# A change to a kernel

A Trainium2 kernel in Tile. Each change is traced through the code before it is run; then its result is given, and at the end why.

## The inputs

From the reference program:

~~~python
D_MODEL = 1024
BATCH = 1
SEQ = 1024
DEPTH = 1
EPS = 1e-6
SSD_HEAD_DIM = 64
D_SSD = D_MODEL
SSD_HEADS = D_SSD // SSD_HEAD_DIM
SSD_GROUPS = 2
SSD_STATE = 128
CONV_K = 4
SSD_CHUNK = 128
CONV_CH = D_SSD + 2 * SSD_GROUPS * SSD_STATE
ATTN_HEAD_DIM = 64
D_ATTN = D_MODEL
ATTN_Q_HEADS = D_ATTN // ATTN_HEAD_DIM
ATTN_KV_HEADS = 2
Q_PER_KV = ATTN_Q_HEADS // ATTN_KV_HEADS
D_KV = ATTN_KV_HEADS * ATTN_HEAD_DIM
WINDOW = 128
ATTN_SCALE = ATTN_HEAD_DIM ** -0.5
D_MIX = D_SSD + D_ATTN
SPLITS = (D_SSD,
          D_SSD + CONV_CH,
          D_SSD + CONV_CH + SSD_HEADS,
          D_SSD + CONV_CH + SSD_HEADS + D_ATTN,
          D_SSD + CONV_CH + SSD_HEADS + D_ATTN + D_KV)
IN_DIM = D_SSD + CONV_CH + SSD_HEADS + D_ATTN + 2 * D_KV
MOE_GROUPS = 8
EXPERTS_PER_GROUP = 8
N_EXPERTS = MOE_GROUPS * EXPERTS_PER_GROUP
TOP_K = 2
D_FF_EXPERT = D_MODEL // 2
MOE_BLOCK = 128
kernel_name = "hymba_ssd_swa_sink_hmoe_block"
_drawn_inputs = setup_inputs
def setup_inputs(seed: int = 0) -> dict:
    key = jax.random.key(seed)
    ks = jax.random.split(key, 20)
    f32 = jnp.float32
    nrm = lambda k, shp, sc: jax.random.normal(k, shp, f32) * sc
    dt0 = jnp.exp(jax.random.uniform(ks[5], (DEPTH, SSD_HEADS), f32)
                  * (math.log(0.1) - math.log(1e-3)) + math.log(1e-3))
    return {
        "x": nrm(ks[0], (BATCH, SEQ, D_MODEL), 1.0),
        "norm_mix": 1.0 + nrm(ks[1], (DEPTH, D_MODEL), 0.02),
        "w_in": nrm(ks[2], (DEPTH, D_MODEL, IN_DIM), D_MODEL ** -0.5),
        "conv_w": nrm(ks[3], (DEPTH, CONV_K, CONV_CH), CONV_K ** -0.5),
        "conv_b": nrm(ks[4], (DEPTH, CONV_CH), 0.02),
        "dt_bias": dt0 + jnp.log(-jnp.expm1(-dt0)),
        "a_log": jnp.log(jax.random.uniform(ks[6], (DEPTH, SSD_HEADS), f32, 1.0, 16.0)),
        "d_skip": 1.0 + nrm(ks[7], (DEPTH, SSD_HEADS), 0.02),
        "ssd_norm": 1.0 + nrm(ks[8], (DEPTH, D_SSD), 0.02),
        "attn_sinks": nrm(ks[9], (DEPTH, ATTN_Q_HEADS), 0.5),
        "attn_norm": 1.0 + nrm(ks[10], (DEPTH, D_ATTN), 0.02),
        "w_out": nrm(ks[11], (DEPTH, D_MIX, D_MODEL), D_MIX ** -0.5),
        "norm_ffn": 1.0 + nrm(ks[12], (DEPTH, D_MODEL), 0.02),
        "w_router_group": nrm(ks[13], (DEPTH, D_MODEL, MOE_GROUPS), D_MODEL ** -0.5),
        "w_router_expert": nrm(ks[14], (DEPTH, D_MODEL, N_EXPERTS), D_MODEL ** -0.5),
        "w_gate": nrm(ks[15], (DEPTH, N_EXPERTS, D_MODEL, D_FF_EXPERT), D_MODEL ** -0.5),
        "w_up": nrm(ks[16], (DEPTH, N_EXPERTS, D_MODEL, D_FF_EXPERT), D_MODEL ** -0.5),
        "w_down": nrm(ks[17], (DEPTH, N_EXPERTS, D_FF_EXPERT, D_MODEL), D_FF_EXPERT ** -0.5),
        "norm_final": 1.0 + nrm(ks[18], (D_MODEL,), 0.02),
    }
def setup_inputs(seed=0):
    import zlib
    import numpy as np
    out = dict(_drawn_inputs(seed))
    spreads = {}
    factors = {'conv_b': 2.998,
     'd_skip': 5.121,
     'ssd_norm': 3.961,
     'attn_sinks': 6.396,
     'attn_norm': 3.609,
     'norm_ffn': 3.287,
     'norm_final': 2.905}
    for name, (base, spread) in spreads.items():
        noise = np.random.default_rng([zlib.crc32(name.encode()), seed]).standard_normal(out[name].shape)
        drawn = base * np.exp(spread * noise) if base else spread * noise
        out[name] = __import__('jax').numpy.asarray(drawn.astype(out[name].dtype))
    for name, factor in factors.items():
        out[name] = (out[name] * factor).astype(out[name].dtype)
    return out
~~~

## The kernel

This version passes the check below. Parts that the changes do not touch are left out, as marked.

~~~python
from contextlib import ExitStack
import concourse.bass as bass
import concourse.tile as tile
from concourse import mybir
from concourse.bass import ds
from concourse.masks import make_identity
F32 = mybir.dt.float32
F32R = mybir.dt.float32r
BF16 = mybir.dt.bfloat16
I32 = mybir.dt.int32
AF = mybir.ActivationFunctionType
OP = mybir.AluOpType
AX = mybir.AxisListType
PSUM = bass.MemoryType.PSUM
DRAM = bass.MemoryType.DRAM
EPS = 1e-6
D = 1024
SEQ = 1024
HALF = 512
NCH = 4
HEADS = 16
PAIRS = 8
GROUPS = 8
EPG = 8
NEXP = 64
FF = 512
SLOTS = 64
GCAP = 192
ROWS = (128, GCAP - 128)
# ... lines 30 to 38 left out
ORDER = [(2 * n + e, i) for n in range(NEXP // 2) for i in range(6) for e in range(2)]
ROOM = (None,) * 9 + (8, 9, 3, 1, 2, 0, 10, 4, 5, 6, 7) + (None,) * 1
class Block:
    def __init__(self, ctx, tc, a, out):
        self.ctx, self.tc, self.nc, self.a, self.out = ctx, tc, tc.nc, a, out
    def constants(self):
# ... lines 45 to 58 left out
        self.before = per.tile([128, 128], BF16, name="before")
# ... lines 60 to 94 left out
        self.first = per.tile([128, 8, 2], F32, name="first")
# ... lines 96 to 99 left out
        self.recs_ov = dram.tile([NOV * SLOTS, REC], F32, name="recs_ov")
        self.acs_d = [dram.tile([64, 128], F32, name=f"acs_d{i}") for i in range(2)]
    def constants_late(self):
# ... lines 103 to 108 left out
        n = NOV * SLOTS // 128
# ... lines 110 to 114 left out
    def rsqrt(self, out, ss, n):
        nc = self.nc
        nc.vector.tensor_scalar(out, ss, 1.0 / n, EPS, op0=OP.mult, op1=OP.add)
        nc.scalar.activation(out, out, AF.Sqrt)
        nc.vector.reciprocal(out, out)
    def half_unit(self, src):
# ... lines 121 to 126 left out
        nc.gpsimd.tensor_tensor(lo, raw, hi.bitcast(F32), op=OP.subtract)
        return hi, lo
    def pe(self, mm):
        return self.tc.keep_in_program_order(mm)
    def pieces_ahead(self, sources, n=2):
        ready = []
        for src in sources:
            ready.append(self.half_unit(src))
            if len(ready) > n:
                yield ready.pop(0)
        yield from ready
    def mm_steps(self, ps, w, acts, first, last):
        h, l = w
        nk = len(acts)
        for k in range(nk):
            for part in range(2):
                self.pe(self.nc.tensor.matmul(ps, h[:, k, :], acts[k][:, part, :],
                                              start=first and k == part == 0, stop=False))
                yield
        for k in range(nk):
            self.pe(self.nc.tensor.matmul(ps, l[:, k, :], acts[k][:, 0, :], start=False,
                                          stop=last and k == nk - 1))
            yield
    def mm(self, ps, w, acts, first, last):
        h, l = w
        nk = len(acts)
        for k in range(nk):
            self.nc.tensor.matmul(ps, h[:, k, :], acts[k][:, 0, :], start=first and k == 0, stop=False)
# ... lines 155 to 159 left out
        return self.act.tile([128, 2, 2, HALF], F32R, name="slot", tag=f"s{n}", bufs=1)
    def split_scaled(self, t, u, gain):
        nc = self.nc
        nc.scalar.activation(t[:, 0, :], u, AF.Copy, scale=gain)
        nc.vector.scalar_tensor_tensor(t[:, 1, :], u, gain, t[:, 0, :].bitcast(F32),
                                       op0=OP.mult, op1=OP.subtract)
# ... lines 166 to 181 left out
    def norm_split(self, k, eng):
        t = self.xn[k]
        self.nc.scalar.activation(t[:, 0, :], self.x[k], AF.Copy)
        eng.tensor_tensor(t[:, 1, :], self.x[k], t[:, 0, :].bitcast(F32), op=OP.subtract)
    def norm_row(self):
        out = {}
        steps = self.scale_steps(self.squares, D, "row0", out, 0)
        next(steps)
        yield
        next(steps)
        self.row = out[0]
        yield
    def start_in(self):
# ... lines 195 to 205 left out
        for k, t in enumerate(self.xg):
# ... lines 207 to 212 left out
        for k, t in enumerate(self.xg):
            nc.vector.scalar_tensor_tensor(t[:, 1, :], self.x[k], self.col(C_GMIX, k),
                                           t[:, 0, :].bitcast(F32), op0=OP.mult, op1=OP.subtract)
        self.raw_ps = self.proj_first(0)
    def projections(self, units, x, out):
        ready = self.pieces_ahead([self.a["w_in"][u, j] for u in units for j in range(2)])
        for u in units:
            ps = self.ps_a.tile([128, HALF], F32, name="acc")
            for j in range(2):
                steps = self.mm_steps(ps, next(ready), x[4 * j:4 * j + 4], j == 0, j == 1)
                for n, _ in enumerate(steps):
                    if j == 1 and n == 11:
                        out(u, ps)
                    yield
    def proj_first(self, u):
        ps = self.ps_a.tile([128, HALF], F32, name="acc")
        todo = [(i, k, 0) for k in range(8) for i in range(2)] + [(0, k, 1) for k in range(8)]
        for n, (i, k, lo) in enumerate(todo):
# ... lines 231 to 233 left out
    def keep_warm(self, pool, n):
        ps = pool.tile([128, 128], F32, name="warm", tag="t" if pool is not self.ps_m else "m")
        for _ in range(n):
            self.tc.keep_in_program_order(
                self.nc.tensor.matmul(ps, self.ident, self.ident, start=True, stop=True))
# ... lines 239 to 259 left out
    def prepare_ssd(self, hf):
        nc = self.nc
        fp = self.fp
        ps = self.ps_a.tile([128, HALF], F32, name="acc")
# ... lines 264 to 274 left out
        nc.scalar.activation(dtT, ps if hf else dtT, AF.Identity, bias=self.prm[:, C_DTB:C_DTB + 1])
        yield
        pt = self.ps_m.tile([128, 64], F32, name="m")
# ... lines 278 to 305 left out
        yield
        pc = self.ps_m.tile([128, 64], F32, name="m")
# ... lines 308 to 313 left out
        pe = self.ps_m.tile([128, 64], F32, name="m")
# ... lines 315 to 319 left out
        nc.vector.tensor_tensor(dte, pe, acs, op=OP.subtract)
        nc.scalar.activation(dte, dte, AF.Exp)
        yield
        pr = self.ps_m.tile([64, 128], F32, name="m")
        self.pe(nc.tensor.transpose(pr, byhead.rearrange("p h c -> p (h c)"), self.ident))
        rows = fp.tile([64, 128], F32, name="rows", bufs=1)
        nc.vector.tensor_copy(rows, pr)
        nc.scalar.dma_start(self.acs_d[hf], rows)
    def prepare_bc(self):
# ... lines 329 to 331 left out
        for g in range(2):
            pb = self.ps_m.tile([128, NCH, 128], F32, name="m")
            for c in range(NCH):
                cs = slice(c * 128, (c + 1) * 128)
# ... lines 336 to 338 left out
            pt = self.ps_m.tile([128, NCH, 128], F32, name="m")
# ... lines 340 to 342 left out
            yield
    def ssd_rows(self, hf, i):
# ... lines 345 to 348 left out
        for h in range(2):
# ... lines 350 to 352 left out
            if h == 0:
                yield
# ... lines 355 to 358 left out
        yield
        for h, t in enumerate(seg):
            for c in range(NCH):
                self.pe(nc.vector.tensor_scalar(t[:, c, :], t[:, c, :],
                                                self.acs[:, c, 2 * i + h:2 * i + h + 1], 0.0,
                                                op0=OP.subtract, op1=OP.min))
# ... lines 365 to 368 left out
        yield
    def ssd_pair(self, i, xs, zs):
        nc, fp = self.nc, self.fp
        g = i // 4
        px = self.ps_m.tile([128, NCH, 128], F32, name="m")
# ... lines 374 to 376 left out
        hs = slice(2 * i, 2 * i + 2)
# ... lines 378 to 384 left out
        yield
        pst = self.ps_m.tile([128, NCH, 128], F32, name="m")
# ... lines 387 to 394 left out
        yield
        seg, erow = self.decays
        po = self.ps_m.tile([128, NCH, 128], F32, name="m")
# ... lines 398 to 400 left out
        pd = self.ps_m.tile([128, NCH, 128], F32, name="m")
# ... lines 402 to 412 left out
        yield
    def add_square(self, acc, u, first, eng=None):
        nc = self.nc
        if first:
# ... lines 417 to 421 left out
    def scale_row(self, acc, n, name, columns=False):
        row = self.wp.tile([128, HALF], F32, name=name, bufs=1)
        ps = self.ps_m.tile([128, HALF], F32, name="m")
# ... lines 425 to 435 left out
        pr = self.ps_m.tile([128, NCH, 128], F32, name="m")
        for c in range(NCH):
            self.nc.tensor.matmul(pr[:, c, :], r[:, c:c + 1].to_broadcast([128, 128]), self.ident,
                                  start=True, stop=True)
        self.nc.scalar.activation(row, pr.rearrange("p c l -> p (c l)"), AF.Copy)
        return row
    def scale_steps(self, acc, n, name, rows, key):
        nc = self.nc
        row = self.wp.tile([128, HALF], F32, name=name, bufs=1)
        ps = self.ps_m.tile([128, HALF], F32, name="m")
# ... lines 446 to 451 left out
        yield
        pr = self.ps_m.tile([128, NCH, 128], F32, name="m")
        for c in range(NCH):
            self.pe(nc.tensor.matmul(pr[:, c, :], r[:, c:c + 1].to_broadcast([128, 128]), self.ident,
                                     start=True, stop=True))
        nc.scalar.activation(row, pr.rearrange("p c l -> p (c l)"), AF.Copy)
        rows[key] = row
        yield
    def attention_pair(self, hf, i, q):
# ... lines 461 to 464 left out
        for bp in range(2):
            S = [self.ps_s.tile([128, 2, 256], F32, name="s") for _ in range(2)]
            bs = slice(2 * bp, 2 * bp + 2)
            for b in range(2):
                blk = 2 * bp + b
                for h in range(2):
                    hp = slice(64 * h, 64 * h + 64)
                    qs, ks = slice(blk * 128, blk * 128 + 128), slice(blk * 128, blk * 128 + 256)
# ... lines 473 to 481 left out
            if bp == 0:
                yield
        m = fp.tile([128, 2, NCH], F32, name="amin", bufs=1)
        nc.vector.tensor_reduce(m, T, axis=AX.X, op=OP.min)
# ... lines 486 to 491 left out
        for bp in range(2):
            bs = slice(2 * bp, 2 * bp + 2)
            nc.gpsimd.tensor_tensor(T[:, :, bs, 0:128], T[:, :, bs, 0:128],
                                    den[:, :, bs, None].to_broadcast([128, 2, 2, 128]), op=OP.mult)
        yield
        o = None
        for bp in range(2):
            pt = self.ps_m.tile([128, 4, 128], F32, name="m")
# ... lines 500 to 506 left out
            yield
            if bp == 0:
                o = self.ps_m.tile([128, NCH, 128], F32, name="m")
            for b in range(2):
                blk = 2 * bp + b
                head = hf == 0 and blk == 0
                for h in range(2):
                    hp = slice(64 * h, 64 * h + 64)
# ... lines 515 to 519 left out
            if bp == 0:
                yield
        self.o = o
        yield
# ... lines 524 to 535 left out
    def mixer(self, hf):
# ... lines 537 to 540 left out
        att, ssd, rows = [], [], {}
        slots = SLOT[hf]
        self.mix = (ssd, att, rows)
# ... lines 544 to 552 left out
        def out(u, ps):
# ... lines 554 to 562 left out
            elif u < 6:
                j = u - 2
                t = fp.tile([128, HALF], F32, name=f"bc{j}", bufs=1)
# ... lines 566 to 590 left out
        def values():
            pt = self.ps_m.tile([128, NCH, 128], F32, name="m")
# ... lines 593 to 595 left out
            nc.vector.tensor_tensor(self.vd, self.v[:, 1:, :], self.v[:, 0:NCH, :], op=OP.subtract)
# ... lines 597 to 615 left out
        def play(stream, length, events):
            at = 0
            for place, what in events:
                while at < place and next(stream, self) is not self:
                    at += 1
                what()
            while at < length and next(stream, self) is not self:
# ... lines 623 to 625 left out
        first = 24 * (len(units) - 24)
        at = lambda u: 24 * (u - units[0])
        prep, bc = self.prepare_ssd(hf), self.prepare_bc()
        dec = {}
        step = lambda g: (lambda: next(g, None))
        def load(i):
            dec[i] = self.ssd_rows(hf, i)
            next(dec[i])
        early = 92 if hf == 0 else 4
        A = {}
        def scores(i):
            A[i] = self.attention_pair(hf, i, q[i])
            next(A[i])
# ... lines 639 to 645 left out
        events += [(at(6) + 26, step(bc)), (at(6) + 32, step(bc)), (early + 70, lambda: load(0)),
                   (early + 71, lambda: next(dec[0]))]
        events += [(at(7) + 10, lambda: scores(0)), (at(7) + 22, lambda: next(A[0]))]
        play(stream, first + 72, sorted(events, key=lambda e: e[0]))
        G = {}
        for i in range(PAIRS):
            def heads(i=i):
                G[i] = self.ssd_pair(i, xs[i], zs[i])
                next(G[i])
            def scanned(i=i):
                next(G[i])
                gated(i, self.u, self.col(C_GSSD, i))
            def summed(i=i):
                next(A[i])
                attended(i, self.o.rearrange("p c l -> p (c l)"))
            events = [(10, step(A[i])), (18, step(A[i])), (20, step(A[i])), (21, lambda i=i: next(dec[i])),
                      (28, summed), (30, heads), (42, lambda i=i: next(G[i])), (62, scanned)]
            if i + 1 < PAIRS:
                events += [(34, lambda i=i: scores(i + 1)), (46, lambda i=i: next(A[i + 1])),
                           (50, lambda i=i: load(i + 1)), (66, lambda i=i: next(dec[i + 1]))]
                if i == 4:
                    first_row = self.scale_steps(self.gsq0, 512, "row0", rows, 0)
                    events += [(26, step(first_row)), (44, step(first_row))]
                length = 72
            else:
                last = [self.scale_steps(asq, D, "row2", rows, 2)]
                events += [(48, step(last[0])), (60, step(last[0])),
                           (94, lambda: last.append(self.scale_steps(self.gsq, 512, "row1", rows, 1))),
                           (94, lambda: next(last[1]))]
                events.append((2, self.split_6))
                stream = self.out_part = self.project_out(hf)
                length = 96
            play(stream, length, sorted(events, key=lambda e: e[0]))
            if i + 1 == PAIRS:
                self.last_row = last[1]
            if i == 3:
                self.gsq0 = self.gsq
    def project_out(self, hf):
        nc, wp = self.nc, self.wp
        ssd, att, rows = self.mix
# ... lines 686 to 692 stand in the diff
        ready = self.pieces_ahead([self.a["w_out"][m, 0] for m in range(8)] +
# ... lines 694 to 699 stand in the diff
                                         start=m == 0 and c == 0, stop=m == 7, skip_group_check=True))
            pt = self.ps_m.tile([128, NCH, 128], F32, name="m")
            for c in range(NCH):
                self.pe(nc.tensor.transpose(pt[:, c, :], o[:, c * 128:(c + 1) * 128], self.ident))
            hq = hqt[:, m // 2 % 2, m % 2, :].rearrange("p (c l) -> p c l", l=128)
            if m == 7:
                nc.scalar.activation(hq, pt, AF.Copy)
            else:
                nc.vector.tensor_copy(hq, pt)
            for c in range(NCH):
                junk = wp.tile([128, 128], F32, name="junk", bufs=1)
                nc.scalar.activation(junk, pt[:, c, :], AF.Square, accum_out=ss[:, c, m:m + 1])
            dst = self.hbuf[sl, m * 128:(m + 1) * 128].rearrange("(c p) d -> p c d", p=128)
            nc.scalar.dma_start(dst, hq)
        row = None
        for part in (0, 2, 1):
            if part == 2:
                yield self
# ... lines 718 to 721 left out
            if part == 1 and hf == 0:
                self.norm_rooms(1)
            for m in range(8):
                if part == 2 and m == 1:
                    next(self.last_row)
                ps = self.ps_a.tile([128, HALF], F32, name="acc")
                if part == 0:
                    yield from self.mm_steps(ps, next(ready), ssd[:4], True, True)
                elif part == 1:
                    for n, _ in enumerate(self.mm_steps(ps, next(ready), ssd[4:], True, True)):
                        if n == 7 and m:
                            out_of(m - 1)
                else:
                    for j in range(2):
                        for _ in self.mm_steps(ps, next(ready), att[4 * j:4 * j + 4], j == 0, j == 1):
                            pass
                o = ot[m // 4][:, m // 2 % 2, m % 2, :]
                if part == 0:
                    nc.sync.dma_start(o, xs[m, :, sl])
                if part == 1:
                    t = self.tp.tile([128, HALF], F32, name="otmp", tag="sq", bufs=2)
                else:
                    t = hqt[:, m // 2 % 2, m % 2, :]
                with self.tc.high_priority():
                    nc.vector.tensor_tensor(t, ps, rows[part], op=OP.mult)
# ... lines 747 to 754 stand in the diff
                            self.add_square(self.squares, self.x[k], k == 0, nc.gpsimd)
                    if m == 4:
                        row = self.norm_row()
                        next(row)
                    if m == 5:
                        next(row)
                    if m > 4:
                        for k in range(*{5: (0, 3), 6: (3, 6), 7: (6, 8)}[m]):
                            self.norm_scale(k)
                elif part == 1:
                    self.norm_split(m, nc.gpsimd)
        out_of(7)
        if hf == 1:
            self.prefetch(3, 0)
        steps = self.route(hf, lg, ss)
        next(steps)
        if hf == 0:
            self.finish_route = lambda: next(steps, None)
# ... lines 773 to 779 stand in the diff
            next(steps, None)
    def route(self, hf, lg, ss):
        nc, wp = self.nc, self.wp
        def t3(name, n):
            return wp.tile([128, NCH, n], F32, name=name, bufs=1)
        def bc(x, n):
            return x.to_broadcast([128, NCH, n])
        def first_max(x, one, top):
            nc.vector.tensor_reduce(top, x, axis=AX.X, op=OP.max)
            c = t3("fm", 8)
            nc.vector.tensor_tensor(c, x, bc(top, 8), op=OP.is_equal)
            nc.vector.tensor_tensor(c, c, self.down8[:, None, :].to_broadcast([128, NCH, 8]), op=OP.mult)
            idx = t3("fi", 1)
            nc.vector.tensor_reduce(idx, c, axis=AX.X, op=OP.max)
            nc.vector.tensor_tensor(one, self.down8[:, None, :].to_broadcast([128, NCH, 8]), bc(idx, 8),
                                    op=OP.is_equal)
            return idx
        def own_group(dst, x64):
# ... lines 798 to 800 left out
            nc.vector.tensor_reduce(dst, w.rearrange("p c g e -> p c e g"), axis=AX.X, op=OP.add)
        half = slice(NCH * hf, NCH * hf + NCH)
        rec = self.rec[:, half, :]
        Lg, Le = lg[:, :, 0:8], lg[:, :, 8:72]
        oneg, topg = t3("oneg", 8), t3("topg", 1)
        lin, one1, one2 = t3("lin", 8), t3("one1", 8), t3("one2", 8)
        v1, v2 = t3("v1", 1), t3("v2", 1)
        loc = t3("loc", 8)
        A = self.member[hf]
        with self.tc.high_priority():
            gi = first_max(Lg, oneg, topg)
            own_group(lin, Le)
            first_max(lin, one1, v1)
            nc.vector.scalar_tensor_tensor(lin, one1, NEG, lin, op0=OP.mult, op1=OP.add)
            first_max(lin, one2, v2)
            nc.vector.tensor_tensor(loc, one1, one2, op=OP.add)
            nc.vector.tensor_tensor(A[:, :, 0:64].rearrange("p c (g e) -> p c g e", g=8),
                                    oneg[:, :, :, None].to_broadcast([128, NCH, 8, 8]),
                                    loc[:, :, None, :].to_broadcast([128, NCH, 8, 8]), op=OP.mult)
            nc.vector.tensor_copy(A[:, :, 64:72], oneg)
        yield
        rk = self.ps_m.tile([128, NCH, 72], F32, name="m")
        for c in range(NCH * hf):
            self.pe(nc.tensor.matmul(rk, self.ones_b,
                                     self.member[0][:, c, None, :].to_broadcast([128, NCH, 72]),
                                     start=c == 0, stop=False, skip_group_check=True))
        self.pe(nc.tensor.matmul(rk, self.before, A, start=hf == 0, stop=False, skip_group_check=True))
        for c in range(NCH - 1):
            self.pe(nc.tensor.matmul(rk[:, c + 1:, :], self.ones_b,
# ... lines 830 to 841 stand in the diff
            nc.vector.tensor_tensor(g2, rk[:, :, 64:72], oneg, op=OP.mult)
            nc.vector.tensor_reduce(rg, g2, axis=AX.X, op=OP.add)
            nc.vector.tensor_reduce(bad, pos, axis=AX.X, op=OP.max)
            nc.vector.tensor_scalar(bad, bad, float(SLOTS) + 0.5, None, op0=OP.is_ge)
            nc.vector.scalar_tensor_tensor(bad, rg, float(GCAP) - 0.5, bad, op0=OP.is_ge, op1=OP.max)
            one0 = t3("one0", 1)
            nc.vector.scalar_tensor_tensor(one0, bad, 0.5, oneg[:, :, 0:1], op0=OP.is_lt, op1=OP.mult)
            nc.vector.tensor_tensor(self.first[:, half, :], pos[:, :, 0:2], bc(one0, 2), op=OP.mult)
        if hf == 1:
            yield
# ... lines 852 to 867 stand in the diff
        nc.vector.reciprocal(v1, v1)
        nc.vector.tensor_tensor(v1, v1, pg, op=OP.mult)
        nc.vector.tensor_tensor(v2, v2, v1, op=OP.mult)
        gate = rec[:, :, 11:19]
        nc.vector.tensor_tensor(gate, one1, bc(v1, 8), op=OP.mult)
        nc.vector.tensor_tensor(g2, one2, bc(v2, 8), op=OP.mult)
        nc.vector.tensor_tensor(gate, gate, g2, op=OP.add)
        nc.vector.tensor_tensor(self.over[:, half, :], oneg, bc(bad, 8), op=OP.mult)
    def run(self):
        tc, ctx = self.tc, self.ctx
        self.per = ctx.enter_context(tc.tile_pool(name="per", bufs=1))
        self.act = ctx.enter_context(tc.tile_pool(name="actp", bufs=1, side="right"))
        dense = ExitStack()
        self.wp = dense.enter_context(tc.tile_pool(name="wp", bufs=1, side="right"))
        self.ps_a = dense.enter_context(tc.tile_pool(name="ps_a", bufs=2, space=PSUM))
        self.ps_s = dense.enter_context(tc.tile_pool(name="ps_s", bufs=2, space=PSUM))
        self.ps_m = dense.enter_context(tc.tile_pool(name="ps_m", bufs=4, space=PSUM))
        front = ExitStack()
        self.fp = front.enter_context(tc.tile_pool(name="front", bufs=1))
# ... lines 887 to 890 left out
        self.nw, self.chunks = 0, []
        self.mixer(0)
        self.tp = self.fp
        for _ in self.out_part:
            pass
# ... lines 896 to 898 left out
        self.tp = dense.enter_context(tc.tile_pool(name="late", bufs=1, side="right"))
        for _ in self.out_part:
            pass
# ... lines 902 to 905 left out
    def load(self, e, i, queue=None):
        n = self.nw % len(ROOM)
        self.nw += 1
        if ROOM[n] is None:
            pool = self.wl if n < 9 else self.mp
            t = pool.tile([128, 2048], F32, name="wt", tag=f"wt{n}", bufs=1)
        else:
            t = self.act.tile([128, 2048], F32, name="wt", tag=f"s{ROOM[n]}", bufs=1)
        name, h = ("w_gate", "w_up", "w_down")[i // 2], i % 2
        src = self.a[name][e]
        if len(src.shape) == 3:
            src = src.rearrange("o d f -> (o d) f")
        if name == "w_down":
            src = src.rearrange("(j p a) n -> j p (a n)", j=2, a=2)[h]
        else:
            src = src.rearrange("(p k) f -> p (k f)", k=8)[:, 2048 * h:2048 * h + 2048]
        queue = queue or self.nc.sync
        self.tc.keep_in_program_order(queue.dma_start(t, src))
        self.chunks.append(t)
    def prefetch(self, part, m):
        have = {0: 0, 2: m, 1: 9 + m // 2, 3: len(ROOM) - 3}[part]
        while len(self.chunks) < have:
            self.load(*ORDER[self.nw], self.nc.sync)
    def weights(self, e, i):
        while len(self.chunks) < 2:
            self.load(e, 2 * i + len(self.chunks))
        a, b = self.chunks.pop(0), self.chunks.pop(0)
        return [t.rearrange("p (a n) -> p a n", a=2 if i == 2 else 4) for t in (a, b)]
    def record_sums(self, pool, tag, ps, g, t, q, halves):
        nc, n = self.nc, ROWS[t]
        for half in halves:
            at = self.place[:, NCH * half:NCH * half + NCH]
            if g or t:
                at = pool.tile([128, NCH], F32, name="at", bufs=4)
                nc.vector.tensor_scalar(at, self.place[:, NCH * half:NCH * half + NCH],
                                        -float(g * GCAP + 128 * t), None, op0=OP.add)
            oh = pool.tile([128, NCH, n], F32, name=f"roh{t}", tag=tag or f"roh{t}", bufs=2 if tag == "xe" else 1)
            nc.vector.tensor_tensor(oh, self.iota[:, None, :n].to_broadcast([128, NCH, n]),
                                    at[:, :, None].to_broadcast([128, NCH, n]), op=OP.is_equal)
            yield
            for c in range(NCH):
                self.tc.keep_in_program_order(
# ... lines 948 to 961 stand in the diff
    def records_ahead(self):
# ... lines 963 to 976 stand in the diff
        rt = mp.tile([128, 2, REC], F32, name="rt", bufs=3)
        idx = mp.tile([128, 2], I32, name="idx", bufs=3)
        for t, n in enumerate(ROWS):
            q = slice(0, n)
            yield from self.record_sums(mp, "xe" if t and not g else "ye", ps, g, t, q, (0, 1) if g else (1,))
            base = self.void[q, t, :] if g else self.ahead[q, t, :]
            with self.tc.high_priority():
# ... lines 984 to 995 stand in the diff
            for _ in o:
                pass
    def slots(self, n):
        nc, mp = self.nc, self.mp
        g, pr = divmod(n, 4)
        rt = self.recs[g][0]
        oh = mp.tile([128, 2, 2, SLOTS], F32, name="oh", bufs=1)
        for t, rows in enumerate(ROWS):
            q, shape = slice(0, rows), [rows, 2, SLOTS]
            nc.vector.tensor_tensor(oh[q, t], self.iota[q, None, :SLOTS].to_broadcast(shape),
                                    rt[q, t, 3 + 2 * pr:5 + 2 * pr, None].to_broadcast(shape), op=OP.is_equal)
        return n, rt, oh
    def slot_infos(self, n, rt, oh):
        nc, mp = self.nc, self.mp
        pr = n % 4
        ps = self.ps_t.tile([128, REC], F32, name="t")
        for t, rows in enumerate(ROWS):
            q = slice(0, rows)
            self.pe(nc.tensor.matmul(ps, oh[q, t].rearrange("p e s -> p (e s)"), rt[q, t, :],
# ... lines 1015 to 1020 left out
        for e in range(2):
            own = slice(SLOTS * e, SLOTS * e + SLOTS)
            c = 11 + 2 * pr + e
            nc.vector.tensor_scalar(info[own, 2:3], ps[own, c:c + 1], 2.0, None, op0=OP.mult)
        GT = mp.tile([128, GCAP], F32, name="GT", bufs=2)
        nc.vector.tensor_scalar(GT, self.rowno, info[:, 0:1], 0.5, op0=OP.is_equal, op1=OP.mult)
        return idx, info, GT
    def gather(self, n, idx):
        self.nc.gpsimd.indirect_dma_start(
            out=self.xg[n % 2], out_offset=None, in_=self.hbuf,
            in_offset=bass.IndirectOffsetOnAxis(ap=idx, axis=0),
            bounds_check=SEQ - 1, oob_is_err=False)
    def channels(self, n, xe, k4):
        nc = self.nc
        ps = self.ps_t.tile([128, 4, 2 * SLOTS], F32, name="t")
# ... lines 1036 to 1038 left out
        nc.vector.tensor_tensor(xe[:, k4:k4 + 4, :], ps,
                                self.prm[:, C_GFFN + k4:C_GFFN + k4 + 4, None]
                                .to_broadcast([128, 4, 2 * SLOTS]), op=OP.mult)
    def xe_tile(self):
        return self.mp.tile([128, 8, 2 * SLOTS], F32, name="xe", bufs=2)
    def piece(self, a):
        if not self.chunks:
            self.load(*ORDER[self.nw])
# ... lines 1047 to 1050 left out
    def pair_in(self, xe, ps):
        for h in range(2):
            w = [self.piece(4) for _ in range(2)]
            for k in range(4):
                for e in range(2):
                    self.pe(self.nc.tensor.matmul(
                        ps[64 * e:64 * e + 64, :], xe[:, 4 * h + k, SLOTS * e:SLOTS * e + SLOTS],
                        w[e][:, k, :], start=h == k == 0, stop=h == 1 and k == 3))
                yield
# ... lines 1060 to 1063 left out
    def hidden(self, sh, pu, info):
        nc = self.nc
        hid = sh[:, 1].rearrange("q (c p) -> q c p", c=4)
        for j in range(2):
            cols = slice(256 * j, 256 * j + 256)
            nc.vector.scalar_tensor_tensor(hid[:, 2 * j:2 * j + 2, :],
                                           pu[:, cols].rearrange("q (p a) -> q a p", a=2), info[:, 1:2],
# ... lines 1071 to 1073 left out
    def hidden_rows(self, hid):
        nc = self.nc
        pt = self.ps_t.tile([128, 4, 128], F32, name="t")
# ... lines 1077 to 1082 left out
    def pair_out(self, n, hT, info):
        nc, mp = self.nc, self.mp
        ps = [self.bank() for _ in range(2)]
        for j in range(2):
            w = [self.piece(2) for _ in range(2)]
            for a in range(2):
                for half in range(2):
                    for e in range(2):
                        self.pe(nc.tensor.matmul(ps[half][64 * e:64 * e + 64, :],
                                                 hT[:, 2 * j + a, 64 * e:64 * e + 64],
                                                 w[e][:, a, 512 * half:512 * half + 512],
                                                 start=j == a == 0, stop=j == a == 1))
        y = mp.tile([128, D], F32, name="ye", tag="ye", bufs=1)
        for half, o in enumerate(self.halves(self.xg[n % 2])):
            v = lambda t: t.rearrange("q (p k) -> q p k", k=8)
            nc.vector.scalar_tensor_tensor(v(y[:, 512 * half:512 * half + 512]), v(ps[half]), info[:, 2:3], o,
                                           op0=OP.mult, op1=OP.add)
# ... lines 1100 to 1107 stand in the diff
    def finish(self, n, acc):
        g = n // 4
        last = g + 1 == GROUPS
        for t, rows in enumerate(ROWS):
            done = self.mp.tile([128, D], F32, name="done", tag="xe" if t else "ye", bufs=2 if t else 1)
            self.finish_rows([o.rearrange("q (p k) -> q p k", k=8) for o in acc[t]],
                             self.recs[g][1][:rows, t:t + 1], slice(0, rows), done,
                             self.mp.tile([128, 512], F32, name="junk", bufs=1), last)
    def expert_hidden(self, x, wg, wu):
        nc, mp = self.nc, self.mp
        pg = self.ps_g.tile([128, 2, 256], F32, name="g")
        for w, half in ((wg, 0), (wu, 1)):
            for k in range(8):
                for j in range(2):
                    nc.tensor.matmul(pg[64 * j:64 * j + 64, half, :], x[:, k, :],
# ... lines 1123 to 1128 left out
        pt = self.ps_t.tile([128, 2, 2, SLOTS], F32, name="t")
        for a in range(2):
            nc.tensor.transpose(pt[:, a].rearrange("p j s -> p (j s)"), hid[:, a, :], self.ident)
        hT = mp.tile([128, 2, 2, SLOTS], F32, name="hTe", bufs=2)
        nc.vector.tensor_copy(hT, pt)
        return hT
    def expert_out(self, hT, wd):
        pd = self.ps_d.tile([128, 512], F32, name="d")
        for n in range(4):
            j, a = divmod(n, 2)
            for half in range(2):
                self.nc.tensor.matmul(pd[64 * half:64 * half + 64, :], hT[:, a, j, :],
                                      wd[j][:, a, 512 * half:512 * half + 512], start=n == 0, stop=n == 3)
# ... lines 1142 to 1145 left out
    def scatter(self, dst, idx, src, n, group):
        st = self.nc.gpsimd.indirect_dma_start(
            out=dst, out_offset=bass.IndirectOffsetOnAxis(ap=idx, axis=0), in_=src, in_offset=None,
            bounds_check=n - 1, oob_is_err=False)
        for other in group:
            self.tc.declare_no_dep(st.ins, other.ins, reason="rows of other tokens")
        group.append(st)
    def finish_rows(self, parts, idx, q, y, junk, last):
        nc, mp = self.nc, self.mp
        s = mp.tile([128, 2], F32, name="sfin", bufs=2)
        for h, o in enumerate(parts):
            cols = slice(512 * h, 512 * h + 512)
# ... lines 1158 to 1172 left out
    def experts(self, ctx):
        nc, tc = self.nc, self.tc
        self.mp = ctx.enter_context(tc.tile_pool(name="mp", bufs=1, side="right", reuse_waits="tile"))
        self.ps_t = ctx.enter_context(tc.tile_pool(name="ps_t", bufs=2, space=PSUM))
        self.ps_c = ctx.enter_context(tc.tile_pool(name="ps_c", bufs=1, space=PSUM))
        self.ps_w = ctx.enter_context(tc.tile_pool(name="ps_w", bufs=1, space=PSUM))
        mp = self.mp
        self.xg = [mp.tile([128, D], F32, name=f"xg{i}") for i in range(2)]
        for h in self.xg:
            nc.gpsimd.memset(h, 0.0)
        self.rowno = mp.tile([128, GCAP], F32, name="rowno")
        nc.gpsimd.iota(self.rowno, pattern=[[1, GCAP]], base=0, channel_multiplier=0,
                       allow_small_or_imprecise_dtypes=True)
        self.warm = mp.tile([1, 1], F32, name="warm")
        nc.vector.memset(self.warm, 1.0)
# ... lines 1188 to 1210 stand in the diff
            g, pr = divmod(n, 4)
            if 0 < n < pairs - 1:
                self.gather(n + 1, toks[n + 1][0])
            pg = self.bank()
            gate = self.pair_in(xe, pg)
            if n + 1 == pairs:
# ... lines 1217 to 1223 stand in the diff
            sh = self.gate_act(pg, info)
            pu = self.bank()
            self.weave(self.pair_in(xe, pu), *([self.records(g + 2)] if pr == 1 and g + 2 < GROUPS else []))
            todo = self.slots(n + 2) if n + 2 < pairs else None
            hid = self.hidden(sh, pu, info)
            if n + 1 < pairs:
                xe = self.xe_tile()
                self.channels(n + 1, xe, 0)
            hT = self.hidden_rows(hid)
            if n + 1 < pairs:
                self.channels(n + 1, xe, 4)
            else:
                tc.keep_in_program_order(nc.scalar.activation(self.warm, self.warm, AF.Sqrt))
            if todo:
                toks[n + 2] = self.slot_infos(*todo)
            if before and pr == 0:
                self.finish(*before[:2])
                tc.keep_in_program_order(nc.scalar.activation(self.warm, self.warm, AF.Silu))
            y = self.pair_out(n, hT, info)
            if pr == 0:
                a0, a1, a2 = [self.ps_c.tile([128, 512], F32, name=f"c{i}") for i in range(3)]
                acc = [(a0, a1), (a2[0:64], a2[64:128])]
            if pr == 0 and g == 1:
# ... lines 1247 to 1250 left out
    def overflow_table(self):
        nc, mp = self.nc, self.mp
        def t(name, *n, dt=F32):
            nonlocal used
# ... lines 1255 to 1262 left out
        room = mp.tile([128, 1024], F32, name="room", tag="xe", bufs=2)
# ... lines 1264 to 1270 left out
        rk = self.ps_t.tile([128, 9, 8], F32, name="t")
# ... lines 1272 to 1276 left out
        nc.gpsimd.iota(lim, pattern=[[SLOTS, 16]], base=0, channel_multiplier=0,
# ... lines 1278 to 1283 left out
        nc.vector.tensor_reduce(nb, more, axis=AX.X, op=OP.add)
# ... lines 1285 to 1288 left out
        nc.vector.tensor_scalar(b64, base[:, 0:8], float(SLOTS), None, op0=OP.mult)
# ... lines 1290 to 1294 left out
        nc.vector.tensor_reduce(dst, row, axis=AX.X, op=OP.add)
# ... lines 1296 to 1298 left out
        for c in range(8):
            self.scatter(self.recs_ov, dsti[:, c:c + 1], self.rec[:, c, :], NOV * SLOTS, self.ov_stores)
# ... lines 1301 to 1307 left out
        nc.vector.tensor_reduce(gid, past, axis=AX.X, op=OP.add)
        nc.vector.tensor_copy(self.ovt[:, 0:NOV], gid[0:1, :])
        nc.vector.tensor_copy(self.ovt[:, NOV:NOV + 1], base[0:1, 8:9])
    def overflow(self):
        nc, tc = self.nc, self.tc
        mp = self.mp = self.ctx.enter_context(tc.tile_pool(name="ovp", bufs=1, side="right"))
        self.ps_g = self.ctx.enter_context(tc.tile_pool(name="po_g", bufs=2, space=PSUM))
        self.ps_d = self.ctx.enter_context(tc.tile_pool(name="po_d", bufs=2, space=PSUM))
        self.ps_t = self.ctx.enter_context(tc.tile_pool(name="po_t", bufs=2, space=PSUM))
        blocks = nc.values_load(self.ovt[0:1, NOV:NOV + 1], min_val=0, max_val=NOV)
        with tc.For_i(0, blocks, 1) as i:
# ... lines 1319 to 1322 left out
            nc.sync.dma_start(rt, self.recs_ov[ds(i * SLOTS, SLOTS), :])
# ... lines 1324 to 1327 left out
            nc.gpsimd.indirect_dma_start(
                out=hg, out_offset=None, in_=self.hbuf,
                in_offset=bass.IndirectOffsetOnAxis(ap=idx, axis=0), bounds_check=SEQ - 1, oob_is_err=False)
            tg = mp.tile([64, D], F32, name="otg", bufs=1)
            nc.scalar.activation(tg, hg, AF.Copy, scale=rt[:, 2:3])
            x = mp.tile([128, 8, SLOTS], F32, name="ox", bufs=1)
            for k in range(8):
                pt = self.ps_t.tile([128, SLOTS], F32, name="t")
                nc.tensor.transpose(pt, tg[:, 128 * k:128 * k + 128], self.ident[:64, :64])
                nc.vector.tensor_scalar(x[:, k, :], pt, self.col(C_GFFN, k), None, op0=OP.mult)
            for le in range(EPG):
# ... lines 1339 to 1342 left out
                for half in range(2):
                    nc.scalar.activation(y[:, 512 * half:512 * half + 512], pd[64 * half:64 * half + 64, :],
# ... lines 1345 to 1349 left out
            self.finish_rows(self.halves(hg), idx, slice(0, 64), tg,
# ... lines 1351 to 1354 left out
def host_layout(v):
# ... lines 1356 to 1372 left out
    rows = np.concatenate([np.arange(1024)] + [1024 + pair(i) for i in range(8)])
    wo = w_out[rows].reshape(4, 4, 128, 128, 8).transpose(4, 0, 2, 1, 3)
# ... lines 1375 to 1378 left out
    prm[:, C_DSK:C_DSK + 8] = np.repeat(f("d_skip")[0].reshape(8, 2), 64, axis=1).T
    prm[:, C_GSSD:C_GSSD + 8] = kp(f("ssd_norm")[0])
    prm[:, C_GATT:C_GATT + 8] = kp(f("attn_norm")[0][rows[1024:] - 1024])
# ... lines 1382 to 1386 left out
    w_r = np.concatenate([f("w_router_group")[0], f("w_router_expert")[0]], axis=1)
# ... lines 1388 to 1400 left out
def kernel(**inputs):
    import numpy as np
    import concourse.bacc as bacc
    from concourse.bass_utils import run_bass_kernel_spmd
# ... lines 1405 to 1416 left out
~~~

## The check

Each version is built for the chip and then run in the instruction-level simulator with its race detector on. The run must end, and the outputs must be finite and agree with the reference within bounds. A version can fail by a data race, a semaphore race, a deadlock, NaN or inf, wrong values, a read of memory that it has not written, or a refusal by the build. The simulator fills memory that was never written with NaN and refuses most reads of bytes that still belong to an earlier tile. Tile gives a tile its slot at its first write; tiles of one tag take their slots in the order in which the code first writes them, while other ready work may be reordered; a deadlock over slots is found when the kernel is built.

## Change 1, to the kernel above

~~~diff
--- before.py
+++ after.py
@@ -686,7 +686,7 @@
         slots = SLOT[hf]
         sl = slice(hf * HALF, hf * HALF + HALF)
         xs = self.a["xT"].rearrange("(p m) t -> m p t", m=8)
-        lg = self.ps_s.tile([128, NCH, 72], F32, name="s")
+        lg = None
         ss = wp.tile([128, NCH, 8], F32, name="ss", bufs=1)
         ot = [self.slot(n).bitcast(F32) for n in slots["o"]]
         hqt = self.slot(slots["hq"]).bitcast(F32)
@@ -694,6 +694,9 @@
                                   [self.a["w_out"][m, 2 + j] for m in range(8) for j in range(2)] +
                                   [self.a["w_out"][m, 1] for m in range(8)])
         def out_of(m):
+            nonlocal lg
+            if m == 0:
+                lg = self.ps_s.tile([128, NCH, 72], F32, name="s")
             o = ot[m // 4][:, m // 2 % 2, m % 2, :]
             for c in range(NCH):
                 self.pe(nc.tensor.matmul(lg[:, c, :], o[:, c * 128:(c + 1) * 128], self.wr[:, m, :],
@@ -747,8 +750,12 @@
                 nc.vector.tensor_tensor(o, o, t, op=OP.add)
                 if hf == 1:
                     self.prefetch(part, m)
-                    if part == 1 and m == 4:
-                        self.records_ahead()
+                    if part == 2 and m in (3, 6):
+                        if m == 3:
+                            ahead = self.records_ahead()
+                        next(ahead)
+                    if part == 1 and m == 0:
+                        next(ahead)
                 elif part == 2:
                     if m < 4:
                         for k in (2 * m, 2 * m + 1):
@@ -773,7 +780,8 @@
         else:
             next(steps)
             ps = self.ps_s.tile([128, 1], F32, name="s")
-            self.first_sums(self.tp, 1, ps)
+            for _ in self.first_sums(1, ps):
+                pass
             self.first_idx = self.per.tile([128, 1], I32, name="first_idx")
             with self.tc.high_priority():
                 nc.vector.scalar_tensor_tensor(self.first_idx, ps, FAR, self.ahead_no, op0=OP.add, op1=OP.add)
@@ -830,12 +838,12 @@
                                      A[:, c, None, :].to_broadcast([128, NCH - 1 - c, 72]),
                                      start=False, stop=c == NCH - 2, skip_group_check=True))
         if hf == 1:
-            self.keep_warm(self.ps_m, 4)
+            self.keep_warm(self.ps_m, 5)
         gsel, g2, rg, bad = t3("gsel", 1), t3("g2", 8), t3("rg", 1), t3("bad", 1)
         pos = rec[:, :, 3:11]
-        behind = nc.vector.tensor_scalar(gsel, gi, -float(GCAP), 8.0 * GCAP, op0=OP.mult, op1=OP.add)
+        sel = nc.vector.tensor_scalar(gsel, gi, -float(GCAP), 8.0 * GCAP, op0=OP.mult, op1=OP.add)
         if hf == 1:
-            self.pe(behind)
+            self.pe(sel)
         with self.tc.high_priority():
             own_group(lin, rk[:, :, 0:64])
             nc.vector.scalar_tensor_tensor(pos, lin, 1.0, loc, op0=OP.add, op1=OP.mult)
@@ -852,16 +860,17 @@
         nc.vector.tensor_tensor(rg, gsel, rg, op=OP.add)
         nc.vector.scalar_tensor_tensor(self.place[:, half, None], bad, FAR, rg, op0=OP.mult, op1=OP.add)
         s1 = rec[:, :, 2:3]
-        nc.vector.tensor_reduce(s1, ss, axis=AX.X, op=OP.add)
+        behind = self.pe if hf == 1 else (lambda ins: ins)
+        behind(nc.vector.tensor_reduce(s1, ss, axis=AX.X, op=OP.add))
+        pe = t3("pe", 8)
+        behind(nc.vector.tensor_tensor(pe, Lg, bc(topg, 8), op=OP.subtract))
+        behind(nc.vector.tensor_tensor(v2, v2, v1, op=OP.subtract))
         self.rsqrt(s1, s1, D)
-        pe = t3("pe", 8)
-        nc.vector.tensor_tensor(pe, Lg, bc(topg, 8), op=OP.subtract)
         nc.vector.tensor_tensor(pe, pe, bc(s1, 8), op=OP.mult)
         nc.scalar.activation(pe, pe, AF.Exp)
         pg = t3("pg", 1)
         nc.vector.tensor_reduce(pg, pe, axis=AX.X, op=OP.add)
         nc.vector.reciprocal(pg, pg)
-        nc.vector.tensor_tensor(v2, v2, v1, op=OP.subtract)
         nc.vector.tensor_tensor(v2, v2, s1, op=OP.mult)
         nc.scalar.activation(v2, v2, AF.Exp)
         nc.vector.tensor_scalar(v1, v2, 1.0, None, op0=OP.add)
@@ -948,14 +957,14 @@
                     nc.tensor.matmul(ps[q, t, :], oh[:, c, :], self.rec[:, NCH * half + c, :],
                                      start=half == halves[0] and c == 0,
                                      stop=half == halves[-1] and c == NCH - 1))
-    def first_sums(self, pool, half, ps):
+    def first_sums(self, half, ps):
         nc = self.nc
-        oh = pool.tile([128, NCH, 2, SLOTS], F32, name="oh0", tag="roh0" if pool is self.tp else "xe",
-                       bufs=1 if pool is self.tp else 2)
+        oh = self.tp.tile([128, NCH, 2, SLOTS], F32, name="oh0", bufs=1)
         with self.tc.high_priority():
             nc.vector.tensor_tensor(oh, self.iota[:, None, None, 1:SLOTS + 1].to_broadcast([128, NCH, 2, SLOTS]),
                                     self.first[:, NCH * half:NCH * half + NCH, :, None]
                                     .to_broadcast([128, NCH, 2, SLOTS]), op=OP.is_equal)
+        yield
         for c in range(NCH):
             self.pe(nc.tensor.matmul(ps, oh[:, c].rearrange("p e s -> p (e s)"),
                                      self.rec[:, NCH * half + c, 0:1], start=c == 0, stop=c == NCH - 1))
@@ -963,14 +972,21 @@
         nc = self.nc
         ps = self.ps_s.tile([128, 2, REC], F32, name="s")
         self.ahead = self.per.tile([128, 2, REC], F32, name="ahead")
-        self.first_sums(self.tp, 0, ps[:, 0, 0:1])
         self.ahead_no = self.per.tile([128, 1], F32, name="ahead_no")
-        nc.vector.tensor_copy(self.ahead_no, ps[:, 0, 0:1])
+        first = self.ps_s.tile([128, 1], F32, name="s")
+        steps = [self.first_sums(0, first)]
+        steps += [self.record_sums(self.tp, None, ps, 0, t, slice(0, n), (0,)) for t, n in enumerate(ROWS)]
+        for g in steps:
+            next(g)
+        yield
+        for g in steps:
+            next(g, None)
+        yield
+        nc.vector.tensor_copy(self.ahead_no, first)
         for t, n in enumerate(ROWS):
             q = slice(0, n)
-            for _ in self.record_sums(self.tp, None, ps, 0, t, q, (0,)):
-                pass
             nc.vector.tensor_tensor(self.ahead[q, t, :], ps[q, t, :], self.void[q, t, :], op=OP.add)
+        yield
     def records(self, g):
         nc, mp = self.nc, self.mp
         ps = self.ps_t.tile([128, 2, REC], F32, name="t")
@@ -984,12 +1000,12 @@
                 nc.vector.tensor_tensor(rt[q, t, :], ps[q, t, :], base, op=OP.add)
             nc.vector.tensor_scalar(idx[q, t:t + 1], rt[q, t, 0:1], FAR, None, op0=OP.add)
         self.recs[g] = rt, idx
-    def weave(self, main, *others):
+    def weave(self, main, *others, every=3):
         n = 0
         others = list(others)
         for _ in main:
             n += 1
-            if n % 3 == 0 and others:
+            if n % every == 0 and others:
                 if next(others[0], self) is self:
                     others.pop(0)
         for o in others:
@@ -1100,8 +1116,8 @@
         return y
     def combine(self, n, acc, GT, y):
         pr = n % 4
-        for half in range(2):
-            for t, rows in enumerate(ROWS):
+        for t, rows in enumerate(ROWS):
+            for half in range(2):
                 self.pe(self.nc.tensor.matmul(acc[t][half], GT[:, 128 * t:128 * t + rows],
                                               y[:, 512 * half:512 * half + 512],
                                               start=pr == 0, stop=pr == 3))
@@ -1188,23 +1204,22 @@
         self.stores, self.recs = [], {}
         self.nbank = 0
         self.gather(0, self.first_idx)
-        for _ in self.records(0):
-            pass
         toks = {}
         while self.nw < len(ROOM):
-            self.load(*ORDER[self.nw], nc.gpsimd)
+            self.load(*ORDER[self.nw])
         self.gfin = mp.tile([128, D], F32, name="gfin")
         nc.scalar.dma_start(self.gfin, self.a["gfin"][None].to_broadcast([128, D]))
         nc.vector.memset(self.ovt, 0)
+        self.keep_warm(self.ps_t, 6)
         xe = self.xe_tile()
         for k4 in (0, 4):
             self.channels(0, xe, k4)
         def first_slots():
+            yield from self.records(0)
             for n in range(2):
                 toks[n] = self.slot_infos(*self.slots(n))
                 yield
             self.gather(1, toks[1][0])
-            yield from self.records(1)
         pairs = 4 * GROUPS
         acc, before = None, None
         for n in range(pairs):
@@ -1217,7 +1232,7 @@
                 for _ in range(4):
                     next(gate)
                 self.combine(*before)
-            self.weave(gate, *([first_slots()] if n == 0 else []))
+            self.weave(gate, *({0: [first_slots()], 1: [self.records(1)]}.get(n, [])), every=2 if n == 0 else 3)
             _, info, GT = toks.pop(n)
             if before and n + 1 < pairs:
                 self.combine(*before)
~~~

### Trace

1. The diff, hunk by hunk.
- `project_out`: `lg` (pool `ps_s`, tag "s", 2 slots) is created inside `out_of(0)`.
- `records_ahead` becomes a generator, stepped at part 2 m=3, part 2 m=6 and part 1 m=0 for `hf == 1`.
- The final `first_sums(1, ps)` is drained in a loop.
- `route`: five warm matmuls instead of four. Three DVE operations move up, and for `hf == 1` they are kept in order.
- `first_sums`: own tag `oh0` in `self.tp`, with one yield.
- `records_ahead`: a second "s" tile, `first`.
- `weave`: a keyword `every`.
- `combine`: t becomes the outer loop and half the inner.
- `experts`: `records(0)` moves into `first_slots`, the remaining loads go to the sync queue, six warm matmuls use `ps_t`, and `records(1)` moves into the gate weave of n=1.

2. `lg`. Is it bound before `route(hf, lg, ss)`? `out_of(m - 1)` runs at n == 7 of part 1 for m=1..7, then `out_of(7)`. `nonlocal lg` binds it at m=0. Its first matmul has `start=m == 0 and c == 0`, which clears the bank's bits for all quadrants, and later columns overwrite where the bit is clear, as the Trainium skill's PSUM page states. Bound and initialised.

3. The "s" slots for hf=1. At part 2 m=3 one-hots are written and no "s" tile. At m=6 the matmuls write `first`, then `ps`: two slots. At part 1 m=0 the DVE reads both. `lg` is first written at part 1 m=1, after those reads in code order. The later `[128, 1]` tile takes the other slot. No wait runs backwards.

4. Accumulation groups in `ps` of `records_ahead`. `next(g, None)` runs one generator to its end: t=0 has c=0..3 with start on c=0 and stop on c=3, then t=1 starts on rows 0..63. Its start clears bits in quadrants 0 and 1, but the t=0 group is already complete and data stays. `first` is now in another bank. Harmless.

5. Data for half 0. `self.place`, `self.first` and `self.rec` of half 0 are written by the `finish_route` of hf=0. Its call is in lines left out, so its position is not shown. Part 2 runs only after `yield self`, that is after `mixer(1)`, when `self.tp` is the late pool. `oh0` adds 2 KiB per partition there; the total cannot be formed.

6. `route`. `v2 - v1` now comes earlier. Does anything write v1 in between? In the printed lines v1 is rewritten only by `tensor_scalar(v1, v2, 1.0, ...)`, later. `pe` is created before its first use. `self.pe` is the method and the local `pe` is a separate name. The kept order agrees with the code order, so no value changes.

7. `combine`. The order is now a0, a1, a2[0:64], a2[64:128]. The two writes to a2 touch different quadrants and different column tiles with the same full row span. `start` at pr=0 clears only the written quadrants. Sums are unaffected.

8. `records(0)` in n=0. Its tiles are t=0 "ye" and t=1 "xe". Tag "xe" has two slots: xe for pair 0 takes one, the one-hot the other, and xe for pair 1 comes after the one-hot's matmuls. "ye" is still unused by any y. `weave` drains the rest in `for o in others: for _ in o`, so `toks[0]` and `toks[1]` exist at `toks.pop(0)`. `keep_warm(self.ps_t, 6)` uses tag "t" and its tile has no later reader. Iteration 0 runs.

9. End of n=0. `y = self.pair_out(n, hT, info)` creates `y = mp.tile([128, D], F32, name="ye", tag="ye", bufs=1)` and writes it. Who reads y0? `combine(n, acc, GT, y)` does, with matmuls on `y[:, 512 * half:...]`. The only combines printed in the loop are `self.combine(*before)`, in the last-pair branch and after the gate weave. The assignment of `before` stands in lines left out, but `before[:2]` goes to `finish(n, acc)` and `*before` to `combine`, so it holds the previous pair's n, acc, GT, y.

10. Iteration n=1 in code order:
- `self.gather(2, toks[2][0])`
- `gate = self.pair_in(xe, pg)`
- `self.weave(gate, self.records(1), every=3)`
- `toks.pop(1)`
- `self.combine(*before)`, which reads y0.

Which tag does `records(1)` use? The call is `record_sums(mp, "xe" if t and not g else "ye", ps, g, t, q, (0, 1) ...)`. With g=1, `t and not g` is false for both t, so it is "ye", and `bufs=2 if tag == "xe" else 1` gives one slot. Its one-hots, four in all (t=0 and 1, halves 0 and 1), need the slot that y0 occupies.

11. Is y0's slot free by then? A tile is released after all its accessors, and y0's last ones are the combine matmuls in step 10's last item. `weave` drains `records(1)` completely before it returns, so every one of its instructions precedes that combine in the code, wherever the stepping falls.

Could the scheduler move combine ahead? The record matmuls are wrapped in `self.tc.keep_in_program_order(`, and combine's in `self.pe(`, which is the same call. On TensorE the record matmuls must therefore come first. The cycle is:
- the `tensor_tensor` writing the first one-hot waits for y0's slot;
- y0's slot waits for the combine(0) matmuls;
- the combine(0) matmuls wait behind the record matmuls;
- the record matmuls wait for that one-hot.

Same-tag first writes also keep code order, so the one-hot cannot take the slot before y0 either.

12. Did the earlier placements have this cycle? In the old code `records(1)` ran in the weave of n=0, before y0 was written. `records(g + 2)` runs in the weave of `pair_in(xe, pu)`, after `self.combine(*before)` has read the previous y. Only the new placement at n=1 falls between pair_out(0) and combine(0).

13. Remaining places. `records(2)` is in the second weave of n=1, after combine. `rt` has bufs=3 for groups 0, 1 and 2. `slots(4)` at n=2 needs recs[1], which would exist. The loads moved to the sync queue carry no cast or accumulate, so HWDGE may issue them. Neither `records(2)` nor `slots(4)` comes before the cycle.

14. Weighing. The one certain fault is the single-slot "ye" cycle at n=1, present on every schedule because both matmul groups are pinned. The unknown space total in the late pool is only possible and small. The forecast is a deadlock over slots, found when the kernel is built.

Verdict before the run: it deadlocks (chance of passing: 4 in 100).

### Result

The version deadlocked.

~~~text
DeadlockException: Deadlock detected!
Tile at_7646 (needed by I-7647, InstTensorScalarPtr from kernel.py::949) is waiting for a slot of tag 'at' (without tag= or offset=, a tile's tag is its name) of pool 'mp' (bufs=4); all of that tag's slots are held by at_7584, at_7598, at_7612, at_7620.
Tile GT_7545 (needed by I-7546, InstTensorScalarPtr from kernel.py::1042) is waiting for a slot of tag 'GT' (without tag= or offset=, a tile's tag is its name) of pool 'mp' (bufs=2); all of that tag's slots are held by GT_7466, GT_7485.
Tile roh0_7586 (needed by I-7587, InstTensorTensor from kernel.py::952) is waiting for a slot of tag 'ye' of pool 'mp' (bufs=1); all of that tag's slots are held by ye_7565.
Tile wt_7870 (needed by I-7871, InstDMACopy from kernel.py::932) is waiting for a slot of tag 's0' of pool 'actp' (bufs=1); all of that tag's slots are held by wt_7253.
If the tiles on a line above must be live at the same time, raise bufs= for their tag or give some of them another tag.
  line 1428, in kernel: with tile.TileContext(nc, schedule_with_timeline_sim=True) as tc, ExitStack() as ctx:
~~~

## Trying a fix

Steps 9 to 11 found this: `roh0_7586` is the first one-hot of `records(1)`, and `ye_7565`, the holder of the one slot of "ye", is y0. `records(1)` must precede `pair_out(0)`; the second weave of pair 0 does so and stays outside `first_slots`.

~~~diff
--- before.py
+++ after.py
@@ -1233,5 +1233,5 @@
                     next(gate)
                 self.combine(*before)
-            self.weave(gate, *({0: [first_slots()], 1: [self.records(1)]}.get(n, [])), every=2 if n == 0 else 3)
+            self.weave(gate, *([first_slots()] if n == 0 else []), every=2 if n == 0 else 3)
             _, info, GT = toks.pop(n)
             if before and n + 1 < pairs:
@@ -1239,5 +1239,6 @@
             sh = self.gate_act(pg, info)
             pu = self.bank()
-            self.weave(self.pair_in(xe, pu), *([self.records(g + 2)] if pr == 1 and g + 2 < GROUPS else []))
+            self.weave(self.pair_in(xe, pu), *([self.records(1)] if n == 0 else
+                                               [self.records(g + 2)] if pr == 1 and g + 2 < GROUPS else []))
             todo = self.slots(n + 2) if n + 2 < pairs else None
             hid = self.hidden(sh, pu, info)
~~~

All four one-hots of `records(1)` are now written and read before y0 takes "ye", so no record matmul stands between `pair_out(0)` and its combine. The waits on `at`, `GT` and `wt` should clear with the cycle. `recs[1]` is ready before pair 2 calls `slots(4)`, and `rt` still holds three groups. What stays open is a fault hidden by the deadlock: the left-out timing of `finish_route`. It looks small. Chance of passing: 84 in 100.

The patched version passed the check.

The run confirms that moving `records(1)` to pair 0's second weave ends the deadlock; the patched version was not run on a chip. It cures the fault for the check and adds no kept order, giving up the overlap with pair 1's gate. The cause's "must precede `pair_out(0)`" is too strong: after `combine(0)`, pair 1's second weave is another place, untried. No hunk was tested alone.

## Why change 1 failed

The rule that decides the case is that a first write of a tag with one slot waits for the last reader of the tile that holds it, so that reader may not be kept behind work that needs the new tile. It comes from the message and the code. Before the change, `yield from self.records(1)` inside `first_slots` at n=0 finished ahead of `pair_out`, which protected these lines.

On a chip. The build stops while the instructions are being ordered, so no program exists and nothing reaches a chip.

The trace in hindsight. The forecast of a deadlock was right, and steps 9 to 11 decided it.

Step 1 has a false part: it says that three DVE operations move up in `route`. Two do, the subtraction into `pe` and the subtraction `v2 - v1`; the `tensor_reduce` into `s1` keeps its place and is wrapped in `behind`. Step 6 has one too: v1 is rewritten not only by `tensor_scalar(v1, v2, 1.0, ...)` but also by `nc.vector.reciprocal(v1, v1)` and `nc.vector.tensor_tensor(v1, v1, pg, op=OP.mult)`. Both come later still, so its conclusion that no value changes stands.

Step 8 ends too strongly with "Iteration 0 runs": the message shows `GT_7545`, which `slot_infos` makes for pair 2 in iteration 0, waiting for a slot, since the `GT` of pair 0 is held until combine(0), and that is inside the cycle. None of this affects the outcome.

Step 9 inferred the assignment of `before`, which is in left-out lines, from `finish(*before[:2])` and `combine(*before)`. Step 5 rested on the hidden call of `finish_route`. The patched version passes with the other hunks kept, which settles for this check the open space total and shows no fault in the `lg`, `first` and `combine` changes as they stand together.

To carry over. When a generator that borrows a single-slot tag is moved to another weave, check whether that slot's current tile still has a reader later in code, and whether that reader is pinned behind the generator's own matmuls on the same engine.
